# A change to a kernel

A Trainium2 kernel in raw Bass. Each change is traced through the code before it is run; then its result is given, and at the end why.

## The inputs

From the reference program:

~~~python
D_MODEL = 1024
BATCH = 1
SEQ = 256
DEPTH = 2
N_EVEN = (DEPTH + 1) // 2
N_ODD = DEPTH // 2
RMS_EPS = 1e-6
DA_HEADS = 4
DA_HEAD_DIM = 64
DA_V_DIM = 2 * DA_HEAD_DIM
DA_QK_WIDTH = 2 * DA_HEADS * DA_HEAD_DIM
DA_V_WIDTH = DA_HEADS * DA_V_DIM
Q_BLOCK = 128
ROPE_THETA = 500000.0
ROT_DIM = DA_HEAD_DIM // 4
SUBLN_EPS = 1e-5
SC_WIDTH = 512
SC_GROUPS = 8
SC_KERNEL = 3
EVEN_IN_WIDTH = 2 * DA_QK_WIDTH + DA_V_WIDTH + 3 * SC_WIDTH
EVEN_MIX_WIDTH = DA_V_WIDTH + SC_WIDTH
DN_HEADS = 8
DN_HEAD_DIM = 128
DN_WIDTH = DN_HEADS * DN_HEAD_DIM
DN_CONV = 4
DN_CHUNK = 64
ODD_IN_WIDTH = 4 * DN_WIDTH + 2 * DN_HEADS
D_FF = 3584
N_EXPERTS = 8
TOP_K = 2
EXPERT_D_FF = 3584
MOE_BLOCK = 256
PLE_DIM = 256
kernel_name = "hybrid_diffattn_shortconv_gdn_moe_trunk"
~~~

The reference program's inputs, by name, type and shape:

~~~text
x: float32 [1, 256, 1024]
p: float32 [2, 1, 256, 256]
positions: int32 [1, 256]
ln_mix: float32 [2, 1024]
ln_ffn: float32 [2, 1024]
ln_ple: float32 [2, 1024]
ln_final: float32 [1024]
w_in_even: float32 [1, 1024, 3072]
w_out_even: float32 [1, 1024, 1024]
lam_q1: float32 [1, 64]
lam_k1: float32 [1, 64]
lam_q2: float32 [1, 64]
lam_k2: float32 [1, 64]
subln_gain: float32 [1, 128]
conv_w_short: float32 [1, 3, 512]
w_in_odd: float32 [1, 1024, 4112]
conv_w_qkv: float32 [1, 4, 3072]
a_log: float32 [1, 8]
dt_bias: float32 [1, 8]
onorm_gain: float32 [1, 128]
w_out_odd: float32 [1, 1024, 1024]
w1_dense: float32 [1, 1024, 3584]
w3_dense: float32 [1, 1024, 3584]
w2_dense: float32 [1, 3584, 1024]
w_router: float32 [1, 1024, 8]
w1_moe: float32 [1, 8, 1024, 3584]
w3_moe: float32 [1, 8, 1024, 3584]
w2_moe: float32 [1, 8, 3584, 1024]
w_ple_gate: float32 [2, 1024, 1024]
w_ple_proj: float32 [2, 256, 1024]
~~~

## The kernel

This version passes the check below. Parts that the changes do not touch are left out, as marked.

~~~python
import math
from contextlib import ExitStack
import numpy as np
import concourse.bass as bass
from concourse import mybir
F32 = mybir.dt.float32
F32R = mybir.dt.float32r
I32 = mybir.dt.int32
ALU = mybir.AluOpType
ACT = mybir.ActivationFunctionType
AX = mybir.AxisListType.X
P = 128
SEQ = 256
D = 1024
NT = SEQ // P
KC = D // P
RMS_EPS = 1e-6
# ... lines 18 to 36 left out
SPLIT = 3
# ... lines 38 to 48 left out
C_ID, C_UP, C_ONE, C_IOTA, C_LEV = 0, 128, 256, 384, 512
# ... lines 50 to 58 left out
P_CONV_E = P_QKV_E + 6
P_OUT_E = P_CONV_E + 6
P_MLP = P_OUT_E + 4
# ... lines 62 to 66 left out
P_OUT_O = P_Z + 4
# ... lines 68 to 85 left out
    at = np.arange(HALF)
# ... lines 87 to 105 left out
MLP_ORDER = up_down_order(HALF_FJ)
MLP_AT = {key: P_MLP + i for i, key in enumerate(MLP_ORDER)}
# ... lines 108 to 110 left out
    def __init__(self, turn, base, scale=1):
        self.turn, self.base, self.scale = turn, base, scale
# ... lines 113 to 124 left out
def trunk(nc, a, out):
    ctx = ExitStack()
    with ctx:
        def sb(name, shape, dt=F32):
            return ctx.enter_context(nc.sbuf_tensor(name, shape, dt))
        def sem(name):
            return ctx.enter_context(nc.semaphore(name))
# ... lines 132 to 134 left out
        x_both = sb("x_both", [P, 2 * KC * SEQ], F32R)
        h = sb("h", [P, NT, D])
        hn = sb("hn", [P, NT, D])
        con = sb("con", [P, C_W])
        wba = sb("wba", [P, KC, 2 * HEADS_D])
        wrt = sb("wrt", [P, KC, NE])
        with ExitStack() as place:
            wba_s = place.enter_context(nc.sbuf_tensor("wba_s", [P, KC, 4 * HEADS_D], F32R))
        s4 = sb("s4", [P, SEQ])
# ... lines 144 to 151 stand in the diff
        dtb = sb("dtb", [P, HEADS_D])
        ssq = sb("ssq", [P, 7, NT])
        std = sb("std", [P, 7, NT])
        rstd = sb("rstd", [P, 7, NT])
# ... lines 156 to 185 left out
        ps = ctx.enter_context(nc.psum_tensor("ps", [P, 8, 512], F32))
        xs_both = x_both[:, :].rearrange("p (k u s) -> p k u s", k=KC, u=2)
        xs_hi, xs_lo = xs_both[:, :, 0, :], xs_both[:, :, 1, :]
        ident = con[:, C_ID:C_ID + P]
# ... lines 190 to 195 stand in the diff
            return ap.unsqueeze(2).broadcast_to([P, ap.shape[-1], n])
        def level_mask(l):
# ... lines 198 to 214 left out
        G_MIX, G_FFN, G_PLE, G_SUB, G_ON, G_CW = 0, 16, 32, 48, 49, 50
        GAIN_AT = [G_MIX, G_FFN, G_PLE, G_MIX + KC, G_FFN + KC, G_PLE + KC]
# ... lines 217 to 242 left out
        sil = ar.take(2, 512)
# ... lines 244 to 297 left out
        rb = ar.take(SEQ)
# ... lines 299 to 323 left out
        hi_rdy, lo_rdy = sem("hi_rdy"), sem("lo_rdy")
        piece_used = sem("piece_used")
        small_hi, small_lo = sem("small_hi"), sem("small_lo")
        mix_hi, mix_lo = sem("mix_hi"), sem("mix_lo")
        x_in = [sem(f"x_in{t}") for t in range(NT)]
        id_in, rows_in, out_done = sem("id_in"), sem("rows_in"), sem("out_done")
        small_in = sem("small_in")
        p_in = sem("p_in")
        dve_link, act_link = sem("dve_link"), sem("act_link")
        h_ready = sem("h_ready")
        n_std, n_hn, n_ps, n_hi, n_lo = (sem(x) for x in ("n_std", "n_hn", "n_ps", "n_hi", "n_lo"))
        eps_set, st_ps, st_sb = sem("eps_set"), sem("st_ps"), sem("st_sb")
        ang_rdy, cs_rdy, lam_dot, lam_exp = sem("ang_rdy"), sem("cs_rdy"), sem("lam_dot"), sem("lam_exp")
        qkv_sb, v_sb, c_sb, xb_used, rope_done, mix_conv = (sem(x) for x in (
            "qkv_sb", "v_sb", "c_sb", "xb_used", "rope_done", "mix_conv"))
        qkT_ps, qkT_sb = sem("qkT_ps"), sem("qkT_sb")
        sc_ps, sm_read, sm_rdy, ex_done, a_done = (sem(x) for x in (
            "sc_ps", "sm_read", "sm_rdy", "ex_done", "a_done"))
        aT_ps, aT_sb, av_ps, o_sb, o_sd, o_nrm, oT_ps = (sem(x) for x in (
            "aT_ps", "aT_sb", "av_ps", "o_sb", "o_sd", "o_nrm", "oT_ps"))
        sc_hi, sc_lo = sem("sc_hi"), sem("sc_lo")
        gate_sum, up_sum = sem("gate_sum"), sem("up_sum")
        silu_sb, gated_sb, gated_hi, gated_lo = sem("silu_sb"), sem("gated_sb"), sem("gated_hi"), sem("gated_lo")
        pT_ps, pT_hi, pT_lo, sgm_sb = sem("pT_ps"), sem("pT_hi"), sem("pT_lo"), sem("sgm_sb")
        small_ps, smallT_ps = sem("small_ps"), sem("smallT_ps")
        ba_neg, ba_exp, ba_ln, g_rdy, cum_ps, cum_sb, dcy_rdy = (sem(x) for x in (
            "ba_neg", "ba_exp", "ba_ln", "g_rdy", "cum_ps", "cum_sb", "dcy_rdy"))
        q_pad, cv_done, cv_silu, z_sb, pad_zero = (sem(x) for x in (
            "q_pad", "cv_done", "cv_silu", "z_sb", "pad_zero"))
        l2_sq, c_rdy, nk_rdy, side_ps, side_sb = (sem(x) for x in ("l2_sq", "c_rdy", "nk_rdy", "side_ps", "side_sb"))
        gm_rdy, rc_ps, d_exp, lt_ps, lt_sb, at_rdy = (sem(x) for x in (
            "gm_rdy", "rc_ps", "d_exp", "lt_ps", "lt_sb", "at_rdy"))
# ... lines 356 to 363 stand in the diff
            "od_ss", "od_sum", "od_sd", "od_nrm", "odT_ps", "odT_hi", "odT_lo"))
        lg_max, lg_exp, mk_rdy, rk_ps, tab_rdy = (sem(x) for x in (
            "lg_max", "lg_exp", "mk_rdy", "rk_ps", "tab_rdy"))
        m_sel, m_xg_ps, m_xhi, m_xlo, m_sT_ps, m_sT = (sem(x) for x in (
            "m_sel", "m_xg_ps", "m_xhi", "m_xlo", "m_sT_ps", "m_sT"))
        m_gTps, m_ysb, m_sc, m_add = (sem(x) for x in ("m_gTps", "m_ysb", "m_sc", "m_add"))
        m_hhi, m_hlo, m_y0, m_yhi, m_slot_ps, m_slot = (sem(x) for x in (
            "m_hhi", "m_hlo", "m_y0", "m_yhi", "m_slot_ps", "m_slot"))
# ... lines 372 to 378 stand in the diff
        GATE_BANK = ((2, 3), (6, 7))
        G_BANK = (0, 1, 6, 7)
# ... lines 381 to 388 left out
        def split_of(n, width):
            return tuple(w[:, n % SPLIT, :].rearrange("p (k n) -> p k n", n=width) for w in (w_hi, w_lo))
# ... lines 391 to 485 left out
        def _(pe):
            def split_wait(n):
                pe.wait_ge(lo_rdy, n + 1)
            def product(acc, lhs, rhs, first, final):
                (lh, ll), (rh, rl) = lhs, rhs
                pe.matmul(acc, lh, rh, start=first, stop=False)
                pe.matmul(acc, lh, rl, start=False, stop=False)
                return pe.matmul(acc, ll, rh, start=False, stop=final)
            def first(norm, k):
                if norm is not None:
                    pe.wait_ge(n_lo, KC * norm + k + 1)
            def tokens_out(banks, x, n, half, tiles=NT, norm=None, opening=0, ready_k=None, early=None):
                wh, wl = split_of(n, 512)
                for t in range(tiles):
                    for k in range(4):
# ... lines 501 to 504 left out
                        xk = tuple(v[:, 4 * half + k, t * P:(t + 1) * P] for v in x)
# ... lines 506 to 510 left out
            def channels_out(bank, n, norm=None):
                wh, wl = split_of(n, SEQ)
# ... lines 513 to 528 left out
            def turn_h(n, half, tiles=(0, 1)):
                for t in tiles:
                    for k in range(4):
                        at = (k % 2) * SEQ + t * P
                        chunk = slice((4 * half + k) * P, (4 * half + k + 1) * P)
                        last = pe.transpose(ps[:, N_BANKS[n][2 * half + k // 2], at:at + P], h[:, t, chunk], ident)
                        if t == NT - 1 and k % 2:
                            last.then_inc(n_ps, 1)
            def norm_x(n):
                for t in range(NT):
                    pe.wait_ge(n_hn, NT * n + t + 1)
                    for k in range(KC):
                        at = (k % 2) * SEQ + t * P
                        last = pe.transpose(ps[:, N_BANKS[n][k // 2], at:at + P], hn[:, t, k * P:(k + 1) * P], ident)
                        if t == NT - 1 and k % 2:
                            last.then_inc(n_ps, 1)
# ... lines 545 to 577 left out
            def mix_out(j, half):
                n = P_OUT_E + 2 * (1 - half) + j
                split_wait(n)
                tokens_out((2 * j, 2 * j + 1), (xs_hi, xs_lo), n, half, opening=1)
# ... lines 582 to 617 left out
            for b in range(2):
                for hd in (2 * b, 2 * b + 1):
                    for t in range(NT):
                        at = (hd % 2) * SEQ + t * P
                        last = pe.transpose(ps[:, 4 + b, at:at + P], oat[:, t, hd, :], ident)
# ... lines 623 to 630 stand in the diff
                    for t in range(NT):
                        last = pe.transpose(ps[:, bank, c * SEQ + t * P:c * SEQ + (t + 1) * P],
                                            p_tok[:, t, c * P:(c + 1) * P], ident)
                last.then_inc(pT_ps, 1)
            def hidden(m, s, norm=None):
                n = MLP_AT[m, s]
                split_wait(n)
                if s >= 1:
                    pe.wait_ge(gate_sum if m == 0 else up_sum, s)
                wh, wl = split_of(n, SEQ)
                for c in range(2):
# ... lines 642 to 653 stand in the diff
                    hidden(0, s + 1)
                    hidden(1, s + 1)
                n = MLP_AT[2, s]
                split_wait(n)
# ... lines 658 to 660 left out
                wh, wl = split_of(n, D)
                for half in range(2):
                    for c in range(2):
                        for t in range(NT):
                            at = c * SEQ + t * P
                            cut = slice(half * 512, (half + 1) * 512)
                            last = product(ps[:, 4 + 2 * t + half, :],
                                           (g_hi[:, s % 2, at:at + P], g_lo[:, s % 2, at:at + P]),
# ... lines 669 to 675 stand in the diff
                tok, cut = slice(t * P, (t + 1) * P), slice(j * 512, (j + 1) * 512)
                return product(ps[:, bank, :], (p_hi[:, c, tok], p_lo[:, c, tok]), (wh[:, c, cut], wl[:, c, cut]),
                               c == 0, c == 1)
            pe.wait_ge(pT_lo, 1)
            split_wait(P_PROJ_E)
# ... lines 681 to 685 left out
            pe.wait_ge(h_ready, H_AT[2][0])
            turn_h(2, 0)
            proj_e(0)
            pe.wait_ge(h_ready, H_AT[2][2])
            turn_h(2, 1)
            proj_e(1).then_inc(piece_used, 1)
            def gate_e(j, half, t):
                n = P_GATE_E + 2 * j + half
                if t == 0:
                    split_wait(n)
                wh, wl = split_of(n, 512)
                for k in range(4):
# ... lines 698 to 700 left out
                    xk = tuple(v[:, kk, t * P:(t + 1) * P] for v in (xs_hi, xs_lo))
                    last = product(ps[:, 4 + 2 * j + t, :], xk, (wh[:, k, :], wl[:, k, :]), kk == 0, kk == KC - 1)
                if t == 1:
                    last.then_inc(piece_used, 1)
                elif half == 1:
                    last.then_inc(gate_ps, 1)
# ... lines 707 to 731 left out
            def qkv_part(i, c, ks):
                n = P_QKV_O + i
                wh, wl = split_of(n, SEQ)
# ... lines 735 to 751 left out
            def z_unit(u):
# ... lines 753 to 758 left out
                wh, wl = split_of(n, 512)
                for k in range(4):
                    xk = tuple(v[:, 4 * half + k, t * P:(t + 1) * P] for v in (xs_hi, xs_lo))
# ... lines 762 to 846 left out
            split_wait(P_QKV_O)
            pe.wait_ge(h_ready, H_AT[3][1])
# ... lines 849 to 851 left out
            turn_h(3, 1, (0,))
            pe.wait_ge(h_ready, H_AT[3][2])
            turn_h(3, 1, (1,))
            split_wait(P_QKV_O + 1)
            qkv_part(1, 0, range(0, 4))
# ... lines 857 to 867 stand in the diff
            qkv_part(1, 1, range(KC)).then_inc(piece_used, 1)
            qkv(2)
            pe.wait_ge(g_rdy, 1)
            for t in range(NT):
# ... lines 872 to 878 stand in the diff
            qkv(3)
            qkv(4)
# ... lines 881 to 1001 left out
            wh, wl = split_of(P_OUT_O, 512)
# ... lines 1003 to 1094 left out
            def pair(b, opening, own, following):
# ... lines 1096 to 1112 left out
                def down(s, parts=(0, 1)):
                    for part in parts:
                        i = MOE_AT[2, s, part]
                        ready(i)
                        wh, wl = split_of(i, D)
# ... lines 1118 to 1185 left out
            for j, half, t in ((0, 0, 0), (0, 0, 1), (0, 1, 0), (0, 1, 1), (1, 0, 0), (1, 1, 0), (1, 0, 1), (1, 1, 1)):
# ... lines 1187 to 1189 left out
                wh, wl = split_of(i, 512) if i < SPLIT else (
                    w.rearrange("p (k n) -> p k n", n=512) for w in (last_hi, last_lo))
                for k in range(4):
                    if t == 0 and j == 0:
                        pe.wait_ge(n_lo, KC * 5 + 4 * half + k + 1)
                    xk = tuple(v[:, 4 * half + k, t * P:(t + 1) * P] for v in (xs_hi, xs_lo))
# ... lines 1196 to 1200 left out
        def _(act):
# ... lines 1202 to 1206 left out
            def split(n, slot, used, landed):
                act.wait_ge(raw_in[slot], landed)
                if used is not None:
                    act.wait_ge(piece_used, used)
                act.activation(w_hi[:, n % SPLIT, :], raw[:, slot, :], ACT.Copy).then_inc(hi_rdy, 1)
            ahead = [0]
            def splits(upto):
                while ahead[0] <= upto:
                    n = ahead[0]
                    split(n, RAW_SLOT[n], n - SPLIT + 1 if n >= SPLIT else None, 16 * RAW_USES[n])
                    ahead[0] += 1
            def load_table(f):
                link(act.activation(table, eps6[:, 0:1], f))
            def norm_std(n, h_wait):
                load_table(ACT.Sqrt)
                for t in range(NT):
                    h_wait(t)
                    link(act.activation(hn[:, t, :], h[:, t, :], ACT.Square, accum_out=ssq[:, n, t:t + 1]))
                    act.activation(std[:, n, t:t + 1], ssq[:, n, t:t + 1], ACT.Sqrt, scale=1.0 / D,
                                   bias=eps6[:, 0:1]).then_inc(n_std, 1)
            def h_is(n):
                return lambda t: act.wait_ge(h_ready, H_AT[n][t])
# ... lines 1229 to 1248 stand in the diff
            act.wait_ge(st_sb, 2)
            norm_hi(0)
# ... lines 1251 to 1255 left out
            for n in range(2):
                splits(P_QKV_E + 2 * n + 3)
                act.wait_ge(piece_used, P_QKV_E + 2 * n + 2)
                for t in range(NT):
                    act.activation(qk[:, t, n * 512:(n + 1) * 512], ps[:, 4 + 2 * n + t, :], ACT.Copy).then_inc(qkv_sb, 1)
            splits(P_QKV_E + 7)
            act.wait_ge(piece_used, P_QKV_E + 6)
            for t in range(NT):
                act.activation(vt[:, t, :], ps[:, t, :], ACT.Copy).then_inc(v_sb, 1)
            act.wait_ge(small_in, SMALL_IN)
            act.activation(wba_hi[:, :, :], wba[:, :, :], ACT.Copy).then_inc(small_hi, 1)
            act.activation(wrt_hi[:, :, :], wrt[:, :, :], ACT.Copy).then_inc(small_hi, 1)
            for b in range(2):
                act.wait_ge(qkT_ps, b + 1)
                act.activation(qkT[:, 2 * b:2 * b + 2, :], ps[:, 4 + b, :].rearrange("p (c s) -> p c s", c=2),
                               ACT.Copy).then_inc(qkT_sb, 1)
            splits(P_CONV_E + 2)
            def c_first(m):
                act.wait_ge(piece_used, P_CONV_E + m + 1)
                act.activation(cT[:, 2 * m:2 * m + 2, :], ps[:, CONV_BANK[m], :].rearrange("p (c s) -> p c s", c=2),
                               ACT.Copy).then_inc(c_sb, 1)
            def exps(hd):
                act.wait_ge(sm_rdy, hd + 1)
                for i in range(4):
                    last = act.activation(sm[:, hd % 2, i, :], sm[:, hd % 2, i, :], ACT.Exp, scale=DH ** -0.5,
                                          bias=nb[:, hd % 2, i:i + 1], accum_out=esum[:, hd % 2, i:i + 1])
# ... lines 1282 to 1288 left out
            def heads_in(hd):
                act.wait_ge(av_ps, hd + 1)
                act.activation(oat[:, :, hd, :], ps[:, 5, 0:SEQ].rearrange("p (t v) -> p t v", t=NT), ACT.Copy)
                for t in range(NT):
                    at = t * HEADS_A + hd
                    last = act.activation(osq[:, t, hd, :], ps[:, 5, t * P:(t + 1) * P], ACT.Square,
                                          accum_out=oss[:, at:at + 1])
                last.then_inc(o_sb, 1)
            def sc_first(m):
                act.wait_ge(mix_conv, 2 * m + 2)
                act.activation(xs_hi[:, 4 + 2 * m:6 + 2 * m, :], mix_c[:, 2 * m:2 * m + 2, :], ACT.Copy).then_inc(sc_hi, 1)
# ... lines 1300 to 1322 left out
            act.activation(osd[:, 0:8], oss[:, 0:8], ACT.Sqrt, scale=1.0 / P, bias=eps5[:, 0:1]).then_inc(o_sd, 1)
            splits(P_OUT_E + 2)
            for b in range(2):
# ... lines 1326 to 1339 stand in the diff
                act.activation(g_hi[:, s % 2, :], gated[:, s % 2, :], ACT.Copy).then_inc(gated_hi, 1)
            def p_first(i, bank):
                act.wait_ge(pT_ps, i + 1)
# ... lines 1343 to 1351 stand in the diff
            norm_hi(2, range(0, 4))
            for t in range(NT):
                squared(2, t, 1, H_AT[2][1 + t])
            norm_hi(2, range(4, 8))
            load_table(ACT.Sqrt)
            for t in range(NT):
                half_root(2, t)
            splits(P_GATE_E + 1)
            load_table(ACT.Sigmoid)
            splits(P_GATE_E + 3)
# ... lines 1362 to 1368 stand in the diff
            gate_out(0, 1)
            splits(P_GATE_E + 4)
            for t in range(NT):
                squared(3, t, 0, H_AT[3][0] - 1 + t)
            norm_hi(3, range(0, 4))
            splits(P_GATE_E + 5)
            act.wait_ge(gate_ps, 2)
            gate_out(1, 0)
            act.wait_ge(piece_used, P_GATE_E + 4)
            gate_out(1, 1)
            squared(3, 0, 1, H_AT[3][1])
            norm_hi(3, range(4, 8))
            squared(3, 1, 1, H_AT[3][2])
            load_table(ACT.Sqrt)
# ... lines 1383 to 1390 stand in the diff
            small_out(0, 4 * HEADS_D, 2)
            act.wait_ge(ba_neg, 1)
# ... lines 1393 to 1395 left out
            act.activation(yln[:, :, :], yexp[:, :, 8:16], ACT.Ln, bias=1.0).then_inc(ba_ln, 1)
            act.wait_ge(pad_zero, 1)
            def square(i):
                if i >= 10:
                    act.wait_ge(l2_ps, 3)
# ... lines 1401 to 1404 left out
            def l2_out(u):
                act.wait_ge(l2_ps, u + 1)
                if u:
                    act.wait_ge(side_ps, SIDE_AT["l2", u - 1])
                act.activation(s4[:, :], ps[:, 2 + SIDE_AT["l2", u] % 2, 0:SEQ], ACT.Copy).then_inc(l2_sb, 1)
# ... lines 1410 to 1419 left out
            def silu_z(j):
                act.wait_ge(piece_used, P_Z + 2 * j + 2)
                for t in range(NT):
                    act.activation(zs[:, t, j * 512:(j + 1) * 512], ps[:, t, :], ACT.Silu,
                                   scale=rstd[:, 3, t:t + 1]).then_inc(z_sb, 1)
# ... lines 1425 to 1522 left out
            def heads_hi(g):
                for b in range(2 * g, 2 * g + 2):
                    act.wait_ge(odT_ps, b + 1)
                    act.activation(xs_hi[:, 2 * b:2 * b + 2, :], ps[:, 2 + b, :].rearrange("p (c s) -> p c s", c=2), ACT.Copy,
                                   scale=gT[:, G_ON:G_ON + 1]).then_inc(odT_hi, 1)
# ... lines 1528 to 1558 left out
            for t in range(NT):
                last = act.activation(r_e[:, t, :], r_l[:, t, :], ACT.Exp, scale=rstd[:, 4, t:t + 1],
                                      bias=r_nmx[:, t:t + 1])
# ... lines 1562 to 1568 left out
            def tokens_hi(done, banks=G_BANK):
                for q, bank in enumerate(banks):
                    act.wait_ge(m_xg_ps, done + (q + 1))
                    for c in range(2):
                        k = 2 * q + c
                        last = act.activation(xg_hi[:, k, :], ps[:, bank, c * SEQ:(c + 1) * SEQ], ACT.Copy,
                                              scale=gT[:, GAIN_AT[4] + k:GAIN_AT[4] + k + 1])
                    last.then_inc(m_xhi, 1)
            tokens_hi(0, G_FIRST)
            def pair(b, opening, own, following):
# ... lines 1579 to 1585 left out
                def silu_of(s):
# ... lines 1587 to 1590 left out
                    act.activation(sil[:, s % 2, :], ps[:, 2 * (s % 2), :], ACT.Silu,
                                   scale=gslot[:, u, 1:2]).then_inc(silu_sb, 1)
# ... lines 1593 to 1595 left out
                def y_first(u):
                    i = MOE_AT[2, u * FJ + FJ - 1, 1]
                    act.wait_ge(m_sT, b * 2 + (u + 1))
                    for half in range(2):
# ... lines 1600 to 1603 left out
                        act.activation(y_hi[:, half * 512:(half + 1) * 512], ps[:, 4 + half, :], ACT.Copy,
                                       scale=gslot[:, u, 0:1]).then_inc(m_yhi, 1)
# ... lines 1606 to 1622 left out
                for s in range(STEPS):
# ... lines 1624 to 1634 left out
                    act.activation(g_hi[:, s % 2, :], ps[:, 2 * (s % 2), :], ACT.Copy).then_inc(gated_hi, 1)
# ... lines 1636 to 1651 left out
            def gate_piece(i):
                act.wait_ge(raw_in[i % RAW], npair * (16 * PER_PAIR // RAW) + 16 * (SLOT_USES[i % RAW] + i // RAW + 1))
                if i < SPLIT:
                    act.wait_ge(piece_used, npair * PER_PAIR + (P_MOE + i - SPLIT + 1))
                act.activation(w_hi[:, i, :] if i < SPLIT else last_hi, raw[:, i % RAW, :], ACT.Copy).then_inc(hi_rdy, 1)
            gate_piece(1)
            norm_hi(5, range(0, 4))
            norm_hi(5, range(4, 8))
            load_table(ACT.Sqrt)
            gate_piece(2)
            for t in range(NT):
                half_square(5, t, 0, gated[:, 0, :])
            for t in range(NT):
# ... lines 1665 to 1671 stand in the diff
                    load_table(ACT.Sigmoid)
                act.wait_ge(gt_ps, n + 2)
                act.activation(sil[:, n % 2, :], ps[:, GATE_BANK[t][j], :], ACT.Sigmoid,
                               scale=rstd[:, 5, t:t + 1]).then_inc(sgm_sb, 1)
                if j == 1:
                    load_table(ACT.Sqrt)
                act.wait_ge(h_ready, H_AT[4][1] + n + 1)
# ... lines 1679 to 1685 stand in the diff
        def _(pool):
            pool.wait_ge(g_rdy, 1)
            pool.wait_ge(lo_rdy, raw_free(P_PROJ_O))
            for t in range(NT):
                for g in range(2):
                    pool.tensor_tensor(GM[:, t, 4 * g:4 * g + 4, :], over(below, 4), along(gdec[:, t, 4 * g:4 * g + 4], P),
# ... lines 1692 to 1703 left out
            for t in range(NT):
                for g in range(2):
                    pool.wait_ge(side_sb, SIDE_AT["at", t, g])
                    part = AT[:, t, 4 * g:4 * g + 4, :]
                    pool.tensor_tensor(part, part, over(upper, 4), ALU.mult).then_inc(at_rdy, 1)
        @block.vector
        def _(dve):
# ... lines 1711 to 1720 left out
            def splits(upto):
                while ahead[0] <= upto:
                    n = ahead[0]
                    split(n, RAW_SLOT[n], n + 1)
                    ahead[0] += 1
            dve.memset(eps5[:, :], SUBLN_EPS)
            dve.memset(upad[:, :, 0:SC_TAPS - 1], 0.0)
            dve.memset(eps6[:, :], RMS_EPS).then_inc(eps_set, 1)
            def norm_hn(n):
                for t in range(NT):
                    dve.wait_ge(n_std, NT * n + t + 1)
                    link(dve.reciprocal(rstd[:, n, t:t + 1], std[:, n, t:t + 1]))
                    dve.tensor_scalar(hn[:, t, :], h[:, t, :], rstd[:, n, t:t + 1], None, ALU.mult).then_inc(n_hn, 1)
# ... lines 1734 to 1745 stand in the diff
                dve.reciprocal(rstd[:, n, t:t + 1], std[:, n, t:t + 1]).then_inc(rs_rdy, 1)
            norm_hn(0)
            dve.wait_ge(st_ps, 1)
            link(dve.tensor_copy(gT[:, :], ps[:, 4, 0:62]))
            dve.tensor_copy(cwT[:, :], ps[:, 4, 128:224]).then_inc(st_sb, 1)
            dve.tensor_scalar(gT[:, G_SUB:G_SUB + 1], gT[:, G_SUB:G_SUB + 1], 1.0 - LAM0, None, ALU.mult).then_inc(st_sb, 1)
# ... lines 1752 to 1768 left out
            dve.tensor_scalar(cs[:, 0], ang, -1.0, math.pi / 2, ALU.mult, ALU.add).then_inc(ang_rdy, 1)
# ... lines 1770 to 1774 left out
            dve.tensor_reduce(lamd[:, :], lamp[:, :, :], AX, ALU.add).then_inc(lam_dot, 1)
# ... lines 1776 to 1872 left out
            def add_h(t, half, src):
                piece = h[:, t, half * 512:(half + 1) * 512]
                return dve.tensor_tensor(piece, piece, src, ALU.add)
            for b in range(2):
                dve.wait_ge(mix_hi, b + 1)
                dve.scalar_tensor_tensor(xs_lo[:, 2 * b:2 * b + 2, :], ps[:, 4 + b, :].rearrange("p (c s) -> p c s", c=2),
# ... lines 1879 to 1893 stand in the diff
            for s in range(HALF_FJ):
# ... lines 1895 to 1900 stand in the diff
                dve.wait_ge(up_sum, s + 1)
                dve.wait_ge(silu_sb, s + 1)
                dve.tensor_tensor(gated[:, s % 2, :], gated[:, s % 2, :], sil[:, s % 2, :], ALU.mult).then_inc(gated_sb, 1)
# ... lines 1904 to 1906 left out
            def p_second(i, bank):
                dve.wait_ge(pT_hi, i + 1)
                dve.tensor_tensor(p_lo, ps[:, bank, :].rearrange("p (c s) -> p c s", c=2), p_hi.bitcast(F32),
# ... lines 1910 to 1922 stand in the diff
            norm_lo(2, range(4, 8))
            for t in range(NT):
                half_rstd(2, t)
            splits(P_GATE_E + 3)
            def gate_in(j, t):
                dve.wait_ge(sgm_sb, 2 * j + t + 1)
                link(dve.tensor_tensor(ptmp[:, t, :], sgm[:, t, j * 512:(j + 1) * 512], ps[:, 2 * j + t, :], ALU.mult))
                add_h(t, j, ptmp[:, t, :]).then_inc(h_ready, 1)
# ... lines 1931 to 1939 left out
            norm_lo(3, range(4, 8))
            for t in range(NT):
                half_rstd(3, t)
# ... lines 1943 to 1949 stand in the diff
            link(dve.tensor_tensor(ba[:, :, 8:16], ba[:, :, 8:16], over(dtb[:, :], NT), ALU.add))
            dve.tensor_scalar(yneg[:, :, 0:8], ba[:, :, 0:8], -1.0, None, ALU.mult)
            dve.scalar_tensor_tensor(yneg[:, :, 8:16], ba[:, :, 8:16], -1.0, ba[:, :, 8:16], ALU.mult, ALU.min).then_inc(ba_neg, 1)
            dve.wait_ge(ba_ln, 1)
            link(dve.tensor_scalar(yexp[:, :, 0:8], yexp[:, :, 0:8], 1.0, None, ALU.add))
            dve.reciprocal(beta[:, :, :], yexp[:, :, 0:8])
            link(dve.scalar_tensor_tensor(gdec[:, :, :], ba[:, :, 8:16], 0.0, yln[:, :, :], ALU.max, ALU.add))
            dve.scalar_tensor_tensor(gdec[:, :, :], gdec[:, :, :], -1.0, over(ealog[:, :], NT), ALU.mult, ALU.mult).then_inc(g_rdy, 1)
# ... lines 1958 to 1970 left out
            def compact(block, t):
                return block[:, t, :].rearrange("p (h s) -> p h s", s=HALF)
# ... lines 1973 to 1979 stand in the diff
                dve.tensor_tensor(upo[:, i % 4, :, DN_TAPS - 1:], ps[:, i % 2, :].rearrange("p (c s) -> p c s", c=2),
                                  over(rb, 2), ALU.mult).then_inc(q_pad, 1)
# ... lines 1982 to 1997 left out
            def token_major(key):
# ... lines 1999 to 2001 left out
                dst, scale = (vb, nk[:, t, heads]) if which == "v" else (kbe, dcy[:, t, 1 - t, heads])
                dve.wait_ge(side_ps, n)
                dve.wait_ge(nk_rdy if which == "v" else dcy_rdy, 1)
                dve.tensor_tensor(dst[:, t, heads, :], out_of(2 + n % 2), along(scale, P), ALU.mult).then_inc(side_sb, 1)
# ... lines 2006 to 2137 left out
            for g in range(2):
                dve.wait_ge(od_ps, 2 + g + 1)
                dve.wait_ge(oi_sb, g + 1)
                dve.tensor_tensor(AT[:, 1, 4 * g:4 * g + 4, :], oint[:, 4 * g:4 * g + 4, :], out_of(6 + g),
                                  ALU.add).then_inc(od_sb, 1)
# ... lines 2143 to 2165 left out
            dve.wait_ge(piece_used, P_OUT_O + 2)
            for t in range(NT):
                add_h(t, 0, ps[:, 6 + t, :]).then_inc(h_ready, 1)
            for t in range(NT):
                tokens_split_lo(t, 0)
            p_second(1, 3)
            splits(P_PROJ_O)
# ... lines 2173 to 2179 stand in the diff
            add_h(1, 1, ps[:, 5, :]).then_inc(h_ready, 1)
            half_rstd(4, 0)
            norm_lo(4, range(4, 8), rx_hi, rx_lo)
            splits(P_MOE)
            half_rstd(4, 1)
# ... lines 2185 to 2192 left out
            def tokens_lo(done, banks=G_BANK):
                for q, bank in enumerate(banks):
                    dve.wait_ge(m_xhi, done + (q + 1))
                    for c in range(2):
                        k = 2 * q + c
                        last = dve.scalar_tensor_tensor(xg_lo[:, k, :], ps[:, bank, c * SEQ:(c + 1) * SEQ],
                                                        gT[:, GAIN_AT[4] + k:GAIN_AT[4] + k + 1],
                                                        xg_hi[:, k, :].bitcast(F32), ALU.mult, ALU.subtract)
                    last.then_inc(m_xlo, 1)
# ... lines 2202 to 2208 stand in the diff
                dve.tensor_tensor(r_gt[:, t, :].rearrange("p (e f) -> p e f", e=NE), other, own, ALU.is_gt)
                last = dve.tensor_tensor(r_eq[:, t, :].rearrange("p (e f) -> p e f", e=NE), other, own, ALU.is_equal)
            link(last)
            link(dve.tensor_tensor(r_eq, r_eq, over(con[:, C_LOW:C_LOW + NE * NE], NT), ALU.mult))
            link(dve.tensor_tensor(r_gt, r_gt, r_eq, ALU.add))
# ... lines 2214 to 2323 left out
            def gate_piece(i):
                dve.wait_ge(hi_rdy, npair * PER_PAIR + (P_MOE + i + 1))
                hi, lo = (w_hi[:, i, :], w_lo[:, i, :]) if i < SPLIT else (last_hi, last_lo)
                dve.tensor_tensor(lo, raw[:, i % RAW, :], hi.bitcast(F32), ALU.subtract).then_inc(lo_rdy, 1)
# ... lines 2328 to 2337 left out
            for n, (t, j) in enumerate(((0, 0), (1, 0), (0, 1), (1, 1))):
                part = slice(j * 512, (j + 1) * 512)
                dve.wait_ge(sgm_sb, 2 * NT + n + 1)
                link(dve.tensor_tensor(ptmp[:, n % 2, :], sil[:, n % 2, :], pp[:, t, part], ALU.mult))
                add_h(t, j, ptmp[:, n % 2, :]).then_inc(h_ready, 1)
                dve.wait_ge(h_ready, H_AT[4][1] + n + 1)
                dve.tensor_tensor(hn[:, t, part], h[:, t, part], gfin[:, part], ALU.mult)
                if j == 0:
# ... lines 2346 to 2352 stand in the diff
        "lam_q1", "lam_k1", "lam_q2", "lam_k2", "subln_gain", "conv_w_short", "w_in_odd", "conv_w_qkv",
        "a_log", "dt_bias", "onorm_gain", "w_out_odd", "w1_dense", "w3_dense", "w2_dense",
        "w_router", "w1_moe", "w3_moe", "w2_moe", "w_ple_gate", "w_ple_proj"]
# ... lines 2356 to 2368 left out
~~~

## The check

Each version is built for the chip and then run in the instruction-level simulator with its race detector on. The run must end, and the outputs must be finite and agree with the reference within bounds. A version can fail by a data race, a semaphore race, a deadlock, NaN or inf, wrong values, a read of memory that it has not written, or a refusal by the build. The simulator fills memory that was never written with NaN and refuses most reads of bytes that still belong to an earlier tile. The race detector takes semaphore waits and drains, with what follows from them, as order. Queue order serves between TensorE's matmuls and transposes, except in the row-tile case below; on another engine it does not order a compute instruction's write after an earlier compute instruction's read, whatever the distance. It also counts as data races, when nothing orders them, two engines on one PSUM bank and 32-partition quadrant, reads included; two matmuls from different row tiles of one tiling mode into one bank and quadrant; and two Pool instructions in which different Q7 cores both read or both write the same 16 partitions, the cores being counted from each operand's start partition. A wait on an engine's compute instruction covers its earlier compute instructions. Most reads of SBUF or PSUM bytes last written under another tensor's name are refused, padding included.

## Change 1, to the kernel above

~~~diff
--- before.py
+++ after.py
@@ -144,8 +144,8 @@
         wrt_s = sb("wrt_s", [P, KC, 2 * NE], F32R)
         wba_hi, wba_lo = wba_s[:, :, 0:2 * HEADS_D], wba_s[:, :, 2 * HEADS_D:4 * HEADS_D]
         wrt_hi, wrt_lo = wrt_s[:, :, 0:NE], wrt_s[:, :, NE:2 * NE]
-        ssh = sb("ssh", [P, 5, NT, 2])
-        epsh = sb("epsh", [P, 5, NT])
+        ssh = sb("ssh", [P, 6, NT, 2])
+        epsh = sb("epsh", [P, 6, NT])
         gT = sb("gT", [P, 62])
         cwT = sb("cwT", [P, DN_TAPS * QKV_CHUNKS])
         alog = sb("alog", [P, HEADS_D])
@@ -190,6 +190,8 @@
         upper = con[:, C_UP:C_UP + P]
         ones = con[:, C_ONE:C_ONE + P]
         iota = con[:, C_IOTA:C_IOTA + P]
+        def x_at(n, k):
+            return (k + KC // 2) % KC if n == 1 else k
         def over(ap, n):
             return ap.unsqueeze(1).broadcast_to([P, n, ap.shape[-1]])
         def along(ap, n):
@@ -356,8 +358,8 @@
         bt_rdy, x1_rdy, x1_ps, x1_sb, p_ps, p_sb, x_ps, x_sb = (sem(x) for x in (
             "bt_rdy", "x1_rdy", "x1_ps", "x1_sb", "p_ps", "p_sb", "x_ps", "x_sb"))
         corner_ps, corner_sb, tap_sb = sem("corner_ps"), sem("corner_sb"), sem("tap_sb")
-        mlp_half, gate_ps, rb_ps, rb_sb, l2_ps, l2_sb = (sem(x) for x in (
-            "mlp_half", "gate_ps", "rb_ps", "rb_sb", "l2_ps", "l2_sb"))
+        gate_nrm, gate_ps, rb_ps, rb_sb, l2_ps, l2_sb = (sem(x) for x in (
+            "gate_nrm", "gate_ps", "rb_ps", "rb_sb", "l2_ps", "l2_sb"))
         w_ps, w_sb, u_ps, u_sb, od_ps, od_sb, s_ps, s_sb, oi_ps, oi_sb = (
             sem(x) for x in ("w_ps", "w_sb", "u_ps", "u_sb", "od_ps", "od_sb", "s_ps", "s_sb", "oi_ps", "oi_sb"))
         od_ss, od_sum, od_sd, od_nrm, odT_ps, odT_hi, odT_lo = (sem(x) for x in (
@@ -372,7 +374,7 @@
         half_done, ss_first, ss_eps, rs_rdy, small_sb, pp_sb, gt_ps = (sem(x) for x in (
             "half_done", "ss_first", "ss_eps", "rs_rdy", "small_sb", "pp_sb", "gt_ps"))
         f_first, f_second = sem("f_first"), sem("f_second")
-        H_AT = {1: (3, 4), 2: (6, 7, 8), 3: (10, 11, 12), 4: (15, 16), 6: (19, 20)}
+        H_AT = {1: (2, 3, 4), 2: (6, 7, 8), 3: (10, 11, 12), 4: (15, 16), 6: (19, 20)}
         H_MOE = (3, 4)
         N_BANKS = ((0, 1, 2, 3), (4, 5, 6, 7), (4, 6, 5, 7), (4, 5, 6, 7), (0, 1, 2, 3), (0, 1, 4, 5))
         G_FIRST, G_OWN = (0, 2, 1, 3), (0, 1, 4, 5)
@@ -623,8 +625,17 @@
                 last.then_inc(oT_ps, 1)
             pe.wait_ge(mix_lo, 2)
             mix_out(0, 0)
-            mix_out(1, 0)
-            norm_x(1)
+            split_wait(P_OUT_E + 3)
+            wh, wl = split_of(P_OUT_E + 3, 512)
+            for t in range(NT):
+                for k in range(4):
+                    xk = tuple(v[:, k, t * P:(t + 1) * P] for v in (xs_hi, xs_lo))
+                    last = product(ps[:, 2 + t, :], xk, (wh[:, k, :], wl[:, k, :]), False, k == 3)
+                if t == 0:
+                    last.then_inc(half_done, 1)
+                    pe.wait_ge(h_ready, H_AT[1][0])
+                    turn_h(1, 0)
+            last.then_inc(piece_used, 1)
             def turn_p(i, bank):
                 pe.wait_ge(p_in, 16 + 32 * i)
                 for c in range(2):
@@ -642,12 +653,38 @@
                     for k in range(KC):
                         if c == 0:
                             first(norm, k)
+                        at = x_at(1, k)
                         pe.matmul(ps[:, 2 * m + c, :], wh[:, k, c * P:(c + 1) * P],
-                                  x_both[:, k * 2 * SEQ:(k + 1) * 2 * SEQ], start=(k == 0), stop=False)
-                        last = pe.matmul(ps[:, 2 * m + c, 0:SEQ], wl[:, k, c * P:(c + 1) * P], xs_hi[:, k, :],
+                                  x_both[:, at * 2 * SEQ:(at + 1) * 2 * SEQ], start=(k == 0), stop=False)
+                        last = pe.matmul(ps[:, 2 * m + c, 0:SEQ], wl[:, k, c * P:(c + 1) * P], xs_hi[:, at, :],
                                          start=False, stop=(k == KC - 1))
                 last.then_inc(piece_used, 1)
-            hidden(0, 0, norm=1)
+            split_wait(MLP_AT[0, 0])
+            wh, wl = split_of(MLP_AT[0, 0], SEQ)
+            def hidden_part(c, ks):
+                for k in ks:
+                    first(1, k)
+                    at = x_at(1, k)
+                    pe.matmul(ps[:, c, :], wh[:, k, c * P:(c + 1) * P],
+                              x_both[:, at * 2 * SEQ:(at + 1) * 2 * SEQ], start=(k == 0), stop=False)
+                    last = pe.matmul(ps[:, c, 0:SEQ], wl[:, k, c * P:(c + 1) * P], xs_hi[:, at, :],
+                                     start=False, stop=(k == KC - 1))
+                return last
+            pe.wait_ge(h_ready, H_AT[1][1])
+            turn_h(1, 1, (0,))
+            hidden_part(0, range(0, 4))
+            pe.wait_ge(h_ready, H_AT[1][2])
+            turn_h(1, 1, (1,))
+            hidden_part(1, range(0, 4))
+            hidden_part(0, range(4, KC))
+            hidden_part(1, range(4, KC)).then_inc(piece_used, 1)
+            def root_rows(n, bank):
+                for t in range(NT):
+                    last = pe.matmul(ps[:, bank, t * P:(t + 1) * P], rstd[:, n, t:t + 1].broadcast_to([P, P]), ident,
+                                     start=True, stop=True)
+                last.then_inc(rb_ps, 1)
+            pe.wait_ge(rs_rdy, NT)
+            root_rows(1, 4)
             hidden(1, 0)
             for s in range(HALF_FJ):
                 if s + 1 < HALF_FJ:
@@ -669,7 +706,7 @@
                                            (wh[:, c, cut], wl[:, c, cut]),
                                            s == 0 and c == 0, s == HALF_FJ - 1 and c == 1)
                     if s == HALF_FJ - 1 and half == 0:
-                        last.then_inc(mlp_half, 1)
+                        last.then_inc(half_done, 1)
                 last.then_inc(piece_used, 1)
             def proj(n, c, j, t, bank):
                 wh, wl = split_of(n, D)
@@ -857,11 +894,8 @@
             qkv_part(0, 0, range(4, KC))
             small_product(3, 2, x_both, wba_s, 4 * HEADS_D, small_ps, range(4, KC))
             qkv_part(0, 1, range(KC)).then_inc(piece_used, 1)
-            pe.wait_ge(rs_rdy, 2 * NT)
-            for t in range(NT):
-                last = pe.matmul(ps[:, 6, t * P:(t + 1) * P], rstd[:, 3, t:t + 1].broadcast_to([P, P]), ident,
-                                 start=True, stop=True)
-            last.then_inc(rb_ps, 1)
+            pe.wait_ge(rs_rdy, 3 * NT)
+            root_rows(3, 6)
             pe.wait_ge(small_sb, 1)
             small_turn(0, 7, 4 * HEADS_D, C_S16, smallT_ps)
             qkv_part(1, 0, range(4, KC))
@@ -872,7 +906,7 @@
                 pe.matmul(ps[:, 7, t * 16:t * 16 + 8], upper, gdec[:, t, :], start=True, stop=True)
                 last = pe.matmul(ps[:, 7, t * 16 + 8:t * 16 + 16], ones, gdec[:, t, :], start=True, stop=True)
             last.then_inc(cum_ps, 1)
-            pe.wait_ge(rb_sb, 1)
+            pe.wait_ge(rb_sb, 2)
             for t in range(NT):
                 for g in range(2):
                     decay_sums(t, g)
@@ -1229,20 +1263,20 @@
             def norm_hi(n, chunks=range(KC), x=xs_hi):
                 for k in chunks:
                     act.wait_ge(n_ps, 4 * n + k // 2 + 1)
-                    act.activation(x[:, k, :], ps[:, N_BANKS[n][k // 2], (k % 2) * SEQ:(k % 2 + 1) * SEQ], ACT.Copy,
+                    act.activation(x[:, x_at(n, k), :], ps[:, N_BANKS[n][k // 2], (k % 2) * SEQ:(k % 2 + 1) * SEQ], ACT.Copy,
                                    scale=gT[:, GAIN_AT[n] + k:GAIN_AT[n] + k + 1]).then_inc(n_hi, 1)
             def half_square(n, t, half, junk):
                 ins = act.activation(junk, h[:, t, half * 512:(half + 1) * 512], ACT.Square,
-                                     accum_out=ssh[:, n - 2, t, half:half + 1])
+                                     accum_out=ssh[:, n - 1, t, half:half + 1])
                 if half == 0:
                     ins.then_inc(ss_first, 1)
-                    act.wait_ge(ss_first, NT * (n - 2) + t + 1)
+                    act.wait_ge(ss_first, NT * (n - 1) + t + 1)
                 else:
                     link(ins)
             def half_root(n, t):
-                act.wait_ge(ss_eps, NT * (n - 2) + t + 1)
-                act.activation(std[:, n, t:t + 1], ssh[:, n - 2, t, 1:2], ACT.Sqrt, scale=1.0 / D,
-                               bias=epsh[:, n - 2, t:t + 1]).then_inc(n_std, 1)
+                act.wait_ge(ss_eps, NT * (n - 1) + t + 1)
+                act.activation(std[:, n, t:t + 1], ssh[:, n - 1, t, 1:2], ACT.Sqrt, scale=1.0 / D,
+                               bias=epsh[:, n - 1, t:t + 1]).then_inc(n_std, 1)
             act.wait_ge(eps_set, 1)
             norm_std(0, lambda t: act.wait_ge(x_in[t], 16))
             splits(0)
@@ -1326,14 +1360,27 @@
                 act.wait_ge(oT_ps, b + 1)
                 act.activation(xs_hi[:, 2 * b:2 * b + 2, :], ps[:, 4 + b, :].rearrange("p (c s) -> p c s", c=2),
                                ACT.Copy, scale=gT[:, G_SUB:G_SUB + 1]).then_inc(mix_hi, 1)
+            splits(P_OUT_E + 4)
+            def squared(n, t, half, at):
+                act.wait_ge(h_ready, at)
+                half_square(n, t, half, hn[:, t, half * 512:(half + 1) * 512])
+            def root_row(i, bank):
+                act.wait_ge(rb_ps, i + 1)
+                act.activation(rb, ps[:, bank, 0:SEQ], ACT.Copy).then_inc(rb_sb, 1)
+            for t in range(NT):
+                squared(1, t, 0, H_AT[1][0] - 1 + t)
             splits(P_OUT_E + 5)
-            act.wait_ge(h_ready, H_AT[1][0])
+            norm_hi(1, range(0, 4))
+            for t in range(NT):
+                squared(1, t, 1, H_AT[1][1 + t])
+            for t in range(NT):
+                half_root(1, t)
+            norm_hi(1, range(4, 8))
             act.dma_start(p_tok[:, :, :], a["p"][0, 0].rearrange("(t p) d -> p t d", p=P)).then_inc(p_in, 16)
-            norm_std(1, h_is(1))
-            norm_hi(1)
+            root_row(0, 4)
             for s in range(HALF_FJ):
                 splits(MLP_AT[0, s] + 2)
-                act.wait_ge(gate_sum, s + 1)
+                act.wait_ge(gate_nrm, s + 1)
                 act.activation(sil[:, s % 2, :], sil[:, s % 2, :], ACT.Silu).then_inc(silu_sb, 1)
                 splits(MLP_AT[1, s] + 2)
                 act.wait_ge(gated_sb, s + 1)
@@ -1343,9 +1390,6 @@
                 act.activation(p_hi, ps[:, bank, :].rearrange("p (c s) -> p c s", c=2), ACT.Copy).then_inc(pT_hi, 1)
             p_first(0, 1)
             splits(P_PROJ_E)
-            def squared(n, t, half, at):
-                act.wait_ge(h_ready, at)
-                half_square(n, t, half, hn[:, t, half * 512:(half + 1) * 512])
             for t in range(NT):
                 squared(2, t, 0, H_AT[2][0] - 1 + t)
             splits(P_GATE_E)
@@ -1362,7 +1406,7 @@
             def gate_out(j, t):
                 act.activation(sgm[:, t, j * 512:(j + 1) * 512], ps[:, 4 + 2 * j + t, :], ACT.Sigmoid,
                                scale=rstd[:, 2, t:t + 1]).then_inc(sgm_sb, 1)
-            act.wait_ge(rs_rdy, NT)
+            act.wait_ge(rs_rdy, 2 * NT)
             act.wait_ge(gate_ps, 1)
             gate_out(0, 0)
             act.wait_ge(piece_used, P_GATE_E + 2)
@@ -1383,8 +1427,7 @@
             for t in range(NT):
                 half_root(3, t)
             splits(P_QKV_O + 2)
-            act.wait_ge(rb_ps, 1)
-            act.activation(rb, ps[:, 6, 0:SEQ], ACT.Copy).then_inc(rb_sb, 1)
+            root_row(1, 6)
             def small_out(i, width, bank):
                 act.wait_ge(small_ps, i + 1)
                 act.activation(small_t[i][0:width, :], ps[0:width, bank, :], ACT.Copy).then_inc(small_sb, 1)
@@ -1665,7 +1708,7 @@
                 half_square(5, t, 1, gated[:, 0, :])
                 half_root(5, t)
             gate_piece(3)
-            act.wait_ge(rs_rdy, 4 * NT)
+            act.wait_ge(rs_rdy, 5 * NT)
             load_table(ACT.Sigmoid)
             for n, (t, j) in enumerate(((0, 0), (1, 0), (0, 1), (1, 1))):
                 if n == 3:
@@ -1679,7 +1722,7 @@
                 half_square(6, t, j, gated[:, 0, :])
                 if j == 1:
                     half_root(6, t)
-                    act.wait_ge(rs_rdy, 4 * NT + t + 1)
+                    act.wait_ge(rs_rdy, 5 * NT + t + 1)
                     act.activation(hn[:, t, 0:512], hn[:, t, 0:512], ACT.Copy,
                                    scale=rstd[:, 6, t:t + 1]).then_inc(f_first, 1)
         @block.gpsimd
@@ -1734,12 +1777,12 @@
             def norm_lo(n, chunks=range(KC), hi=xs_hi, lo=xs_lo):
                 for k in chunks:
                     dve.wait_ge(n_hi, KC * n + 2 * (k // 2) + 2)
-                    dve.scalar_tensor_tensor(lo[:, k, :], ps[:, N_BANKS[n][k // 2], (k % 2) * SEQ:(k % 2 + 1) * SEQ],
-                                             gT[:, GAIN_AT[n] + k:GAIN_AT[n] + k + 1], hi[:, k, :].bitcast(F32),
+                    dve.scalar_tensor_tensor(lo[:, x_at(n, k), :], ps[:, N_BANKS[n][k // 2], (k % 2) * SEQ:(k % 2 + 1) * SEQ],
+                                             gT[:, GAIN_AT[n] + k:GAIN_AT[n] + k + 1], hi[:, x_at(n, k), :].bitcast(F32),
                                              ALU.mult, ALU.subtract).then_inc(n_lo, 1)
             def half_eps(n, t):
-                dve.wait_ge(ss_first, NT * (n - 2) + t + 1)
-                dve.tensor_scalar(epsh[:, n - 2, t:t + 1], ssh[:, n - 2, t, 0:1], 1.0 / D, RMS_EPS,
+                dve.wait_ge(ss_first, NT * (n - 1) + t + 1)
+                dve.tensor_scalar(epsh[:, n - 1, t:t + 1], ssh[:, n - 1, t, 0:1], 1.0 / D, RMS_EPS,
                                   ALU.mult, ALU.add).then_inc(ss_eps, 1)
             def half_rstd(n, t):
                 dve.wait_ge(n_std, NT * n + t + 1)
@@ -1879,15 +1922,21 @@
                                          gT[:, G_SUB:G_SUB + 1], xs_hi[:, 2 * b:2 * b + 2, :].bitcast(F32),
                                          ALU.mult, ALU.subtract).then_inc(mix_lo, 1)
             splits(P_OUT_E + 3)
-            for j in range(2):
-                dve.wait_ge(piece_used, P_OUT_E + j + 3)
-                for t in range(NT):
-                    add_h(t, j, ps[:, 2 * j + t, :]).then_inc(h_ready, 1)
-                if j == 0:
-                    splits(P_OUT_E + 5)
-            dve.wait_ge(h_ready, H_AT[1][1])
-            norm_hn(1)
-            norm_lo(1)
+            dve.wait_ge(piece_used, P_OUT_E + 3)
+            for t in range(NT):
+                add_h(t, 0, ps[:, t, :]).then_inc(h_ready, 1)
+            splits(P_OUT_E + 4)
+            for t in range(NT):
+                half_eps(1, t)
+            dve.wait_ge(half_done, 1)
+            add_h(0, 1, ps[:, 2, :]).then_inc(h_ready, 1)
+            norm_lo(1, range(0, 4))
+            dve.wait_ge(piece_used, P_OUT_E + 4)
+            add_h(1, 1, ps[:, 3, :]).then_inc(h_ready, 1)
+            for t in range(NT):
+                half_rstd(1, t)
+            norm_lo(1, range(4, 8))
+            splits(P_OUT_E + 5)
             def half_sum(dst, bank):
                 both = ps[:, bank:bank + 2, :].rearrange("p c (u s) -> p c s u", u=2)
                 return dve.tensor_reduce(dst.rearrange("p (c s) -> p c s", c=2), both, AX, ALU.add)
@@ -1895,6 +1944,11 @@
                 splits(MLP_AT[0, s] + 2)
                 dve.wait_ge(piece_used, MLP_AT[0, s] + 1)
                 half_sum(sil[:, s % 2, :], 0).then_inc(gate_sum, 1)
+                if s == 0:
+                    dve.wait_ge(rb_sb, 1)
+                dve.wait_ge(gate_sum, s + 1)
+                both = sil[:, s % 2, :].rearrange("p (c s) -> p c s", c=2)
+                dve.tensor_tensor(both, both, over(rb, 2), ALU.mult).then_inc(gate_nrm, 1)
                 splits(MLP_AT[1, s] + 2)
                 dve.wait_ge(piece_used, MLP_AT[1, s] + 1)
                 half_sum(gated[:, s % 2, :], 2).then_inc(up_sum, 1)
@@ -1910,13 +1964,17 @@
                                   ALU.subtract).then_inc(pT_lo, 1)
             p_second(0, 1)
             splits(P_PROJ_E)
-            dve.wait_ge(mlp_half, 1)
-            for t in range(NT):
-                add_h(t, 0, ps[:, 4 + 2 * t, :]).then_inc(h_ready, 1)
+            def add_scaled(t, half):
+                piece = h[:, t, half * 512:(half + 1) * 512]
+                dve.scalar_tensor_tensor(piece, ps[:, 4 + 2 * t + half, :], rstd[:, 1, t:t + 1], piece,
+                                         ALU.mult, ALU.add).then_inc(h_ready, 1)
+            dve.wait_ge(half_done, 2)
+            for t in range(NT):
+                add_scaled(t, 0)
             splits(P_GATE_E)
             dve.wait_ge(piece_used, P_PROJ_E)
             for t in range(NT):
-                add_h(t, 1, ps[:, 5 + 2 * t, :]).then_inc(h_ready, 1)
+                add_scaled(t, 1)
             norm_lo(2, range(0, 4))
             for t in range(NT):
                 half_eps(2, t)
@@ -1943,7 +2001,7 @@
             splits(P_QKV_O + 2)
             dve.memset(upo[:, :, :, 0:DN_TAPS - 1], 0.0).then_inc(pad_zero, 1)
             dve.wait_ge(smallT_ps, 1)
-            dve.wait_ge(rs_rdy, 2 * NT)
+            dve.wait_ge(rs_rdy, 3 * NT)
             for t in range(NT):
                 last = dve.tensor_scalar(ba[:, t, :], ps[:, 7, t * 16:(t + 1) * 16], rstd[:, 3, t:t + 1], None, ALU.mult)
             link(last)
@@ -1973,7 +2031,7 @@
             def pad(i):
                 dve.wait_ge(piece_used, P_QKV_O + i + 1)
                 if i == 0:
-                    dve.wait_ge(rb_sb, 1)
+                    dve.wait_ge(rb_sb, 2)
                 if i >= 4:
                     dve.wait_ge(tap_sb, i - 3)
                     dve.wait_ge(cv_done, i - 3)
@@ -2173,7 +2231,7 @@
             for t in range(NT):
                 half_eps(4, t)
             norm_lo(4, range(0, 4), rx_hi, rx_lo)
-            dve.wait_ge(half_done, 1)
+            dve.wait_ge(half_done, 3)
             add_h(0, 1, ps[:, 4, :]).then_inc(h_ready, 1)
             tokens_split_lo(0, 1)
             dve.wait_ge(piece_used, P_OUT_O + 4)
@@ -2202,7 +2260,7 @@
             dve.wait_ge(smallT_ps, 2)
             link(dve.tensor_copy(r_l, ps[:, 1, 0:NT * NE].rearrange("p (t e) -> p t e", t=NT)))
             link(dve.tensor_reduce(r_mx, r_l, AX, ALU.max))
-            dve.wait_ge(rs_rdy, 3 * NT)
+            dve.wait_ge(rs_rdy, 4 * NT)
             dve.scalar_tensor_tensor(r_nmx, r_mx, -1.0, rstd[:, 4, :], ALU.mult, ALU.mult).then_inc(lg_max, 1)
             for t in range(NT):
                 other, own = over(r_l[:, t, :], NE), along(r_l[:, t, :], NE)
@@ -2346,7 +2404,7 @@
                     half_eps(6, t)
                 else:
                     half_rstd(6, t)
-                    dve.wait_ge(rs_rdy, 4 * NT + t + 1)
+                    dve.wait_ge(rs_rdy, 5 * NT + t + 1)
                     dve.tensor_scalar(hn[:, t, 512:D], hn[:, t, 512:D], rstd[:, 6, t:t + 1], None,
                                       ALU.mult).then_inc(f_second, 1)
 _INS = ["x", "p", "positions", "ln_mix", "ln_ffn", "ln_ple", "ln_final", "w_in_even", "w_out_even",
~~~

### Trace

1. Hunks in order.
 - `ssh`, `epsh` grow from 5 to 6 rows (24 bytes per partition).
 - `x_at` rotates the eight x chunks by four for norm 1.
 - Semaphore `mlp_half` is replaced by `gate_nrm`; `H_AT[1]` becomes (2, 3, 4).
 - PE: `mix_out(1, 0)` is unrolled with `turn_h(1, 0)` inside; `norm_x(1)` goes; `hidden_part` and `root_rows` appear (banks 0, 1, 4, 6, 7); `half_done` takes over the MLP signal.
 - PE odd part: `rs_rdy` and `rb_sb` thresholds rise; `root_rows(3, 6)` replaces inline code.
 - ACT: half squares and roots for norm 1, `root_row`, wait on `gate_nrm`, moved p DMA; row index n-1.
 - DVE: halves added separately, `half_eps/half_rstd(1)`, multiplication by `rb`, `add_scaled`, raised thresholds.

2. Counts of the shared semaphores. `h_ready`: `add_h(t, 0)` gives 1 and 2, `add_h(0, 1)` gives 3, `add_h(1, 1)` gives 4, then `add_scaled` gives 5 to 8, matching `H_AT[2]` = (6, 7, 8). `ss_first` and `ss_eps` for norm n start at 2(n-1): norm 1 gives 1, 2 and norm 6 gives 11, 12; rows n-1 run 0 to 5 of 6. `rs_rdy`: norms 1 to 5 end at 2, 4, 6, 8, 10 and norm 6 gives 11, 12; the printed waits 2NT, 3NT, 4NT, 5NT, 5NT+t+1 match norms 2, 3, 4, 5, 6. `n_std` still gets two for norm 1, from `half_root`, and `half_rstd` waits 3 and 4.

3. `half_done`: PE increments it after tile 0 of the unrolled product (1), in the MLP at `s == HALF_FJ - 1 and half == 0` (2), and in the odd output (3, incrementing line left out). DVE waits 1, 2, 3 in that order. One engine increments it in order, so no wait can be met by the wrong event.

4. Unrolled `mix_out(1, 0)`. The old call gave piece `P_OUT_E + 2*(1-0) + 1` = `P_OUT_E + 3`, banks (2, 3), half 0, chunks k. The new code has the same, with start False because the first half opened the banks. After t=0, `pe.wait_ge(h_ready, 2)` needs DVE past `piece_used >= P_OUT_E + 3`, which `mix_out(0, 0)` already gave. No cycle there. `turn_h(1, 0)` writes banks 4 and 5, last read for `mix_hi`/`mix_lo`, and PE has waited `mix_lo` 2. Banks 2 and 3 keep their bits because the transposes touch other banks.

5. Could norm 1 overwrite x chunks that tile 1 of the product still needs? `norm_hi(1, 0..3)` writes slots 4..7. PE is then reading slots 0..3; slots 4..7 were read by the half-1 products, which precede the transposes carrying `n_ps` 5 and 6. Chunks 4..7 go to slots 0..3 after `n_ps` 7 and 8, whose increments follow tile 1 in PE order, and the Trainium skill's TensorE page has matmuls completing in program order. `norm_lo` writes `xs_lo` only after `n_hi`, so it inherits the order. The readers `hidden` and `hidden_part` use `x_at(1, k)`, with `x_both[:, at*2*SEQ...]` and `xs_hi[:, at]` agreeing.

6. Cross-engine progress up to the MLP.
 - ACT: `splits(P_OUT_E + 4)` needs `piece_used` `P_OUT_E + 2`, the earlier half-1 products; then squares at `h_ready` 1 and 2; `splits(P_OUT_E + 5)` needs `P_OUT_E + 3`; `norm_hi` 0..3 at `n_ps` 5, 6.
 - DVE: `half_eps(1)` at `ss_first` 1, 2; `half_done` 1; `add_h(0, 1)`; `norm_lo` 0..3 at `n_hi` 10 and 12, which ACT gives before it waits `h_ready` 3; then `piece_used` `P_OUT_E + 4`, `add_h(1, 1)`.
 - PE: `split_wait(P_MLP)` is met by DVE `splits(P_OUT_E + 4)`; `h_ready` 3, transposes, `hidden_part(0, 0..3)` on `n_lo` 9..12; `h_ready` 4; transposes giving `n_ps` 7, 8.
 - ACT: half-1 squares at 3, 4, `half_root` at `ss_eps` 1, 2, `norm_hi` 4..7. DVE: `half_rstd`, `norm_lo` 4..7. PE then finishes and passes `rs_rdy` 2.
 Raw-slot reuse lines are left out; the lo copies keep piece order. The printed waits close without a cycle.

7. PSUM in the same stretch. DVE reads banks 0 and 1 for `add_h` before PE opens them: `hidden_part` follows `n_lo`, which comes after those adds on DVE. Bank 2 is read while PE writes bank 3. ACT and DVE on banks 4 to 7 are separated by `2*(k//2)+2`, which waits for both chunks of a bank. `hidden_part` opens banks 0 and 1 at k=0 and interleaves them; a `first_mm` clears only its own 2 KiB bank, per the Trainium skill's PSUM page, so neither loses a partial sum. `hidden(1, 0)` writes 2 and 3 after `h_ready` 4.

8. `root_rows(1, 4)`: broadcast `rstd` as lhsT against `ident` gives rstd[token] on every partition, columns t*P. Bank 4 was last read by `norm_lo`, covered by `n_lo` 16. ACT's copy raises `rb_sb` to 1. PE's MLP down products reopen bank 4; their waits are left out, but the data they consume, `gated`, depends on DVE having passed `rb_sb` 1, so the ACT read is ordered if they wait for it as the data requires.

9. Is `rb` free this early? It is `ar.take(SEQ)`, and the arena's offsets (lines 244 to 323) are left out. A collision with `sil`, `gated` or `p_tok` cannot be shown. Bytes shared only with the even mixer would be dead, since ACT writes after `rb_ps`, hence after the mixer's products. The second write, `root_row(1, 6)`, follows the last `gate_nrm`, so DVE's reads are finished. This remains an unprinted risk.

10. Gate loop, s=0, 1, last. DVE: `half_sum` into `sil[s%2]`, `gate_sum` s+1, self-wait on it, multiply, `gate_nrm` s+1; ACT waits `gate_nrm` s+1 before Silu; DVE waits `silu_sb` s+1. PE needs `gate_sum` s only for the bank reuse, and the reduction has read the bank by then. At s=0 DVE's `rb_sb` wait needs ACT `root_row`, which stands before ACT's loop. DVE first needs `hi_rdy` for `P_MLP + 2`, which ACT issues after `root_row`; that piece needs `piece_used` `P_MLP`, already reached. No cycle.

11. Values: gate is scaled per token before Silu; up stays unscaled; `add_scaled` multiplies the down result by `rstd[:, 1, t]` per token partition and adds h. Linearity makes this equal. Its operands are one PSUM tensor, one SBUF tensor and a [P, 1] scalar, which is legal. DVE's own write of `rstd` is ordered: `rs_rdy` 2 to PE, then `half_done` 2 back to DVE. PE and ACT reads of h precede it through `half_done` and `n_std`.

12. Moved code: `squared` is now defined before its first use; its hn junk writes follow PE's norm-0 reads through `h_ready`, and repeated writes are closed by `ss_first` waits or `link`. The p DMA issues later than before, and `turn_p` still waits `p_in`. `wh, wl` seen by `hidden_part` are not reassigned before its four calls.

13. Forecast: no certain fault is found. The riskiest new accesses are the early `rb` use, whose placement is unprinted, and the x chunk overwrite, closed by `act.wait_ge(n_ps, 4 * n + k // 2 + 1)` with the rotation. The version should pass.

Verdict before the run: it passes the check (chance of passing: 85 in 100).

### Result

The version passed the check. It also gave the right result on a Trainium2 chip.

## Why change 1 passed

A near version failed with a data race:

~~~text
RaceCondition: Single-core race (core 0)
WRITE(x_both) without proper synchronization with prior op READ(x_both) which is PE instruction #616, but this WRITE is only synchronized with PE instructions through #612.
Prior Instruction I-2039 :  PE Matmult out=[dt.float32@ps_set+1536:[[4096, 128], [1, 512]]] in=[dt.float32r@w_lo_set:[[6144, 128], [1, 512]], dt.float32r@x_both_set+128:[[4096, 128], [1, 128]]] start_tensor_calc=False stop_tensor_calc=False tile_size=(128, 128) tile_position=(0, 0) 
[cut]
~~~

From that version to this one:

~~~diff
--- before.py
+++ after.py
@@ -191,4 +191,6 @@
         ones = con[:, C_ONE:C_ONE + P]
         iota = con[:, C_IOTA:C_IOTA + P]
+        def x_at(n, k):
+            return (k + KC // 2) % KC if n == 1 else k
         def over(ap, n):
             return ap.unsqueeze(1).broadcast_to([P, n, ap.shape[-1]])
@@ -652,7 +654,8 @@
                         if c == 0:
                             first(norm, k)
+                        at = x_at(1, k)
                         pe.matmul(ps[:, 2 * m + c, :], wh[:, k, c * P:(c + 1) * P],
-                                  x_both[:, k * 2 * SEQ:(k + 1) * 2 * SEQ], start=(k == 0), stop=False)
-                        last = pe.matmul(ps[:, 2 * m + c, 0:SEQ], wl[:, k, c * P:(c + 1) * P], xs_hi[:, k, :],
+                                  x_both[:, at * 2 * SEQ:(at + 1) * 2 * SEQ], start=(k == 0), stop=False)
+                        last = pe.matmul(ps[:, 2 * m + c, 0:SEQ], wl[:, k, c * P:(c + 1) * P], xs_hi[:, at, :],
                                          start=False, stop=(k == KC - 1))
                 last.then_inc(piece_used, 1)
@@ -662,7 +665,8 @@
                 for k in ks:
                     first(1, k)
+                    at = x_at(1, k)
                     pe.matmul(ps[:, c, :], wh[:, k, c * P:(c + 1) * P],
-                              x_both[:, k * 2 * SEQ:(k + 1) * 2 * SEQ], start=(k == 0), stop=False)
-                    last = pe.matmul(ps[:, c, 0:SEQ], wl[:, k, c * P:(c + 1) * P], xs_hi[:, k, :],
+                              x_both[:, at * 2 * SEQ:(at + 1) * 2 * SEQ], start=(k == 0), stop=False)
+                    last = pe.matmul(ps[:, c, 0:SEQ], wl[:, k, c * P:(c + 1) * P], xs_hi[:, at, :],
                                      start=False, stop=(k == KC - 1))
                 return last
@@ -1260,5 +1264,5 @@
                 for k in chunks:
                     act.wait_ge(n_ps, 4 * n + k // 2 + 1)
-                    act.activation(x[:, k, :], ps[:, N_BANKS[n][k // 2], (k % 2) * SEQ:(k % 2 + 1) * SEQ], ACT.Copy,
+                    act.activation(x[:, x_at(n, k), :], ps[:, N_BANKS[n][k // 2], (k % 2) * SEQ:(k % 2 + 1) * SEQ], ACT.Copy,
                                    scale=gT[:, GAIN_AT[n] + k:GAIN_AT[n] + k + 1]).then_inc(n_hi, 1)
             def half_square(n, t, half, junk):
@@ -1774,6 +1778,6 @@
                 for k in chunks:
                     dve.wait_ge(n_hi, KC * n + 2 * (k // 2) + 2)
-                    dve.scalar_tensor_tensor(lo[:, k, :], ps[:, N_BANKS[n][k // 2], (k % 2) * SEQ:(k % 2 + 1) * SEQ],
-                                             gT[:, GAIN_AT[n] + k:GAIN_AT[n] + k + 1], hi[:, k, :].bitcast(F32),
+                    dve.scalar_tensor_tensor(lo[:, x_at(n, k), :], ps[:, N_BANKS[n][k // 2], (k % 2) * SEQ:(k % 2 + 1) * SEQ],
+                                             gT[:, GAIN_AT[n] + k:GAIN_AT[n] + k + 1], hi[:, x_at(n, k), :].bitcast(F32),
                                              ALU.mult, ALU.subtract).then_inc(n_lo, 1)
             def half_eps(n, t):
~~~

The easiest place to break is the reuse of x chunks while `P_OUT_E + 3` is half done. PE issues tile 0, then `turn_h(1, 0)`, then tile 1, which still reads x slots 0 to 3. ACT's `norm_hi(1, range(0, 4))` starts on `n_ps` 5, given before tile 1.

In the near version it wrote `x[:, k, :]`, slots 0 to 3. The message shows the read that this write hits: `ps_set+1536` is bank 3 and `x_both_set+128` is tile 1 of chunk 0, read with `w_lo`. The write is covered only through #612. If #612 is the transpose that raises `n_ps` to 5, two transposes and the first product lie between, making #616 the second product. The writer is likely `norm_hi` for k = 0; the message does not name it.

Now `x_at(1, k)` sends chunks 0 to 3 to slots 4 to 7, whose half-1 readers come earlier on PE. Chunks 4 to 7 go to slots 0 to 3 only after `n_ps` 7 and 8, raised after tile 1. `norm_lo`, `hidden` and `hidden_part` use the same map. The deciding rule, from the message, is that a write must be synchronized past the last read. In the kernel before the change, `norm_x(1)` followed all of `mix_out(1, 0)`, so `n_ps` covered the reads.

The trace in hindsight. Step 5 decided it: it asked whether norm 1 overwrites chunks that tile 1 still reads, and closed it with slots 4 to 7 first and `n_ps` 7 and 8 for slots 0 to 3. Step 1 has one slip: neither `hidden_part` nor `root_rows` touches bank 7, which `turn_h(1, 1, ...)` writes. Steps 6, 8 and 9 rested partly on left-out lines: raw-slot reuse, the PE waits before the down products, and the arena place of `rb`. The simulator pass settles these for the checker, and the chip result was right as well.

To carry over. When a transpose that feeds the next stage is moved into the middle of a product, check which operand slots the rest of that product still reads. The semaphore raised by the transposes covers only the reads issued before them.
